# A change to a kernel

A Trainium2 kernel in raw Bass. Each change is traced through the code before it is run; then its result is given, and at the end why.

## The inputs

From the reference program:

~~~python
D_MODEL = 1024
BATCH = 1
SEQ = 1024
DEPTH = 1
DEC_BATCH = 1
DEC_SEQ = 64
PAST_LEN = 2048
CHUNK = 64
D_SSM = 512
SSM_GROUP = 16
N_GROUPS = D_SSM // SSM_GROUP
N_STATE = 64
N_HEADS = 8
N_KV_HEADS = 2
HEAD_DIM = 64
D_ATTN = N_HEADS * HEAD_DIM
KV_GROUP = N_HEADS // N_KV_HEADS
ROPE_DIM = HEAD_DIM // 4
ROPE_THETA = 500000.0
IDX_HEADS = 8
IDX_DIM = 64
TOPK_KEYS = 256
Q_BLOCK = 64
N_EXPERTS = 64
MOE_TOPK = 6
D_EXPERT = 256
D_SHARED = 256
ROUTED_SCALE = 2.5
MOE_BLOCK = 128
LN_EPS = 1e-5
ALPHA = (2 * DEPTH) ** 0.25
BETA = (8 * DEPTH) ** -0.25
IN_WIDTHS = (D_SSM, D_ATTN, N_KV_HEADS * HEAD_DIM, N_KV_HEADS * HEAD_DIM,
             IDX_HEADS * IDX_DIM, IDX_DIM, IDX_HEADS, 2 * D_MODEL)
IN_SPLITS = tuple(int(s) for s in np.cumsum(IN_WIDTHS)[:-1])
D_IN = sum(IN_WIDTHS)
kernel_name = "hybrid_s5_dsa_moe_stream_step"
~~~

The reference program's inputs, by name, type and shape:

~~~text
x_prompt: float32 [1, 1024, 1024]
x_sample: float32 [1, 64, 1024]
cache_k: float32 [1, 1, 2048, 2, 64]
cache_v: float32 [1, 1, 2048, 2, 64]
cache_idx_k: float32 [1, 1, 2048, 64]
state_ssm_re: float32 [1, 1, 32, 64]
state_ssm_im: float32 [1, 1, 32, 64]
w_in: float32 [1, 1024, 3912]
ssm_a_re: float32 [1, 32, 64]
ssm_a_im: float32 [1, 32, 64]
ssm_log_dt: float32 [1, 32]
ssm_b_re: float32 [1, 32, 64, 16]
ssm_b_im: float32 [1, 32, 64, 16]
ssm_c_re: float32 [1, 32, 16, 64]
ssm_c_im: float32 [1, 32, 16, 64]
ssm_d: float32 [1, 512]
w_glu: float32 [1, 512, 2048]
w_attn_proj: float32 [1, 512, 1024]
w_out: float32 [1, 1024, 1024]
ln1_g: float32 [1, 1024]
ln1_b: float32 [1, 1024]
w_router: float32 [1, 1024, 64]
router_bias: float32 [1, 64]
w_exp_gu: float32 [1, 64, 1024, 512]
w_exp_down: float32 [1, 64, 256, 1024]
w_sh_gu: float32 [1, 1024, 512]
w_sh_down: float32 [1, 256, 1024]
ln2_g: float32 [1, 1024]
ln2_b: float32 [1, 1024]
~~~

## The kernel

This version passes the check below. Parts that the changes do not touch are left out, as marked.

~~~python
from contextlib import ExitStack
import numpy as np
import concourse.bass as bass
from concourse import mybir
F32, I32, U32 = mybir.dt.float32, mybir.dt.int32, mybir.dt.uint32
ALU, ACT, AX = mybir.AluOpType, mybir.ActivationFunctionType, mybir.AxisListType
P = 128
DM = 1024
SEQ, DEC, PAST = 1024, 64, 2048
T = SEQ + DEC
NT = 9
DK = DM // P
HD, NH, NKV = 64, 8, 2
# ... lines 14 to 39 left out
MASK_AT = [sum(keys(j)[1] for j in range(i)) for i in range(NT)]
MASK_W = sum(keys(j)[1] for j in range(NT))
TOK_CHUNKS = [(0, 384), (384, 384), (768, 320)]
CHOOSING = list(range(2, NT))
class Banks:
    def __init__(self):
        self.fills, self.turn, self.at, self.counts, self.reader = [0] * 8, {}, {}, {}, [None] * 8
    def take(self, key, reader, pool, n, value, signals):
# ... lines 48 to 50 left out
        before = [self.reader[b] for b in range(first, first + n)]
        self.at[key] = (first, self.fills[first:first + n])
        if value is None:
            value = self.counts[reader] = self.counts.get(reader, 0) + 1
        for b in range(first, first + n):
            self.reader[b] = (reader, value)
            self.fills[b] += signals
        return first, before
def layer_program(nc, a, out):
    banks = Banks()
    with ExitStack() as ctx:
# ... lines 62 to 177 left out
        mv = sb("mv", [P, 2])
        lst = sb("lst", [P, 4])
        rsc = sb("rsc", [P, 2, NE])
        rbias = sb("rbias", [P, NE])
        v8 = sb("v8", [P, 8])
        i8 = sb("i8", [P, 8], U32)
        idx = sb("idx", [P, NT, 8])
        gate = sb("gate", [P, NT, 8])
        sel = sb("sel", [P, 2, NE])
        cum = sb("cum", [P, NE])
        slot = sb("slot", [P, NT, 8])
        slot_i = sb("slot_i", [P, NT, 8], I32)
        sblk = sb("sblk", [P, NT, 8])
        sin_ = sb("sin_", [P, NT, 8])
        tokid = sb("tokid", [P, NT])
        tab = sb("tab", [P, 2, NBP])
        tid = [sb(f"tid{u}", [P, 1], I32) for u in range(2)]
        bexp = sb("bexp", [P, 4])
        bexp_i = sb("bexp_i", [P, 1], I32)
        brow = sb("brow", [1, P], I32)
        npair = sb("npair", [1, 8])
        npair_i = sb("npair_i", [1, 8], I32)
        full = [sem(f"bank_full{b}") for b in range(8)]
        dve_step = sem("dve_step")
        pool_step = sem("pool_step")
        S = {}
        def s(name):
            if name not in S:
                S[name] = sem(name)
            return S[name]
        def bank(key, j=0):
            f, c = banks.at[key]
            return psum[:, f + j, :]
        def quad(key, n=P):
            return bank(key)[:, 0:4 * P].rearrange("p (q n) -> p q n", q=4)[:, :, 0:n]
        def await_bank(eng, key, j=0):
            f, c = banks.at[key]
            eng.wait_ge(full[f + j], c[j] + 1)
        def take_turned_probs(eng, move, n, q):
            i, _ = ATT[n]
            r, gq = rows(i), group_no[n, q]
            g0, gn = key_groups(i)[q]
            if gq >= 2:
                eng.wait_ge(s("pT_used"), gq - 1)
            w = key_tiles(i)[g0][1]
            await_bank(eng, ("p", n, q))
            move(pT[0:w, gq % 2, :].rearrange("p (c n) -> p c n", c=4)[:, 0:2 * gn, 0:r],
                 quad(("p", n, q), r)[0:w, 0:2 * gn, :]).then_inc(s("pT_ready"), 1)
        block = ctx.enter_context(nc.Block())
        planned_in = lambda i: range(max(0, 11 * (i - 3)), max(0, min(NT * MK, 11 * (i - 2))))
        score_keys = lambda i: [(i, a0, n0) for a0, n0 in split(keys(i)[1], 512)]
        X_PARTS = ((0, 1), (1, 2), (2, 5), (5, NT - 1), (NT - 1, NT))
        x_part = lambda i: next(f"x_loaded{a0}" for a0, a1 in X_PARTS if a0 <= i < a1)
        ATT = [(i, hp_) for i in range(NT) for hp_ in range(NH // 2)]
        key_tiles = lambda i: split(keys(i)[1], P)
        key_groups = lambda i: split(len(key_tiles(i)), 2)
        group_no = {}
        for n, (i, _) in enumerate(ATT):
            for q in range(len(key_groups(i))):
                group_no[n, q] = len(group_no)
        PROMPT, SAMPLE = range(4 * (NT - 1)), range(4 * (NT - 1), 4 * NT)
        EARLY, LATE = [(d, c) for d in range(DK) for c in range(2)], [(d, 2) for d in range(DK)]
        STEPS = EARLY + LATE
        step_no = {dc: m for m, dc in enumerate(STEPS)}
        WAPS = [("early", d) for d in range(DK)] + [("late", d) for d in range(DK)]
        CLEARED = split(NBP - NE, -(-(NBP - NE) // (DK // 2)))
        def ahead(n):
            return n - 2 if ATT[n][0] < NT - 1 else n - 1
        def probs_at(n):
            return pr[n % 3] if ATT[n][0] < NT - 1 else pr_s[n % 2]
        score_no = {}
        for i in CHOOSING:
            for _, c0, w in score_keys(i):
                for h in range(NH):
                    score_no[i, c0, h] = len(score_no)
        @block.tensor
        def _(pe):
            def claim(key, reader, value=None, pool=tuple(range(8)), n=1, signals=1):
                first, before = banks.take(key, reader, pool, n, value, signals)
                for name, v in {b for b in before if b}:
                    pe.wait_ge(s(name), v)
                return first
            def filled(ins, key, j=0):
                ins.then_inc(full[banks.at[key][0] + j], 1)
            mm, tr = pe.matmul, pe.transpose
            pe.wait_ge(s("constants"), 8)
            for i in range(NT):
                r = rows(i)
                pe.wait_ge(s(x_part(i)), 16)
                for half in range(2):
                    b = claim(("x", i, half), "xT_ready")
                    for q in range(4):
                        k = 4 * half + q
                        last = tr(psum[:, b, q * P:q * P + r], xin[i][0:r, k::DK], ident[0:r, 0:r])
                    filled(last, ("x", i, half))
            pe.wait_ge(s("param_rows"), 1)
            b = claim("par", "par_ready")
            filled(tr(psum[:, b, 0:80], pst[0:80, :], ident[0:80, 0:80]), "par")
            pe.wait_ge(s("xT_ready"), 2 * NT)
            pe.wait_ge(s("w_u_loaded"), 16)
            for t in range(BL):
                if t == 4:
                    pe.wait_ge(s("c_loaded"), 16 * 32)
                    b = claim("c", "c_turned")
                    for n in range(4):
                        last = tr(psum[:, b, n * P:(n + 1) * P], cst[:, n // 2, n % 2, :], ident[:])
                    filled(last, "c")
                b = claim(("u", t), "u2_ready")
                for k in range(DK):
                    last = mm(psum[:, b, :], xT[:, k, t:SEQ:BL], w_u[:, k, :], start=k == 0, stop=k == DK - 1)
                filled(last, ("u", t))
            b = claim("u_s", "u64_ready")
# ... lines 290 to 293 left out
            for q4 in range(8):
                b = claim(("ut", q4), "uT_ready")
# ... lines 296 to 300 left out
            b = claim("uts", "uT_ready")
# ... lines 302 to 306 left out
            for q4 in range(8):
                b = claim(("bt", q4), "bopT_ready")
# ... lines 309 to 315 left out
            for gp in range(GP):
                b = claim(("b", gp), "b_ready")
# ... lines 318 to 324 left out
            for q4 in range(4):
                for e in range(2):
                    claim(("k", q4, e), "k_ready")
# ... lines 328 to 336 left out
            def z_index(i):
# ... lines 338 to 340 left out
                for key, c0, n in (("iq", 0, 512), ("ik", 512, 72)):
                    b = claim((key, i), "zi_ready", i + 1)
# ... lines 343 to 346 left out
            def turn_index(i):
                r = rows(i)
                pe.wait_ge(s("zi_roped"), i + 1)
                b = claim(("ikT", i), "ikT_ready")
                filled(tr(psum[:, b, 0:r], zi[0:r, i % 2, 512:640], ident[0:r, 0:r]), ("ikT", i))
                if i in CHOOSING:
                    b = claim(("iqT", i), "iqT_ready")
# ... lines 354 to 356 left out
            def scores(i):
# ... lines 358 to 362 left out
                for _, c0, n in score_keys(i):
                    for h in range(NH):
                        b = claim(("s", i, c0, h), "rel_ready")
# ... lines 366 to 370 left out
            for i in range(NT):
# ... lines 372 to 376 left out
                if i == 7:
                    pe.wait_ge(s("cik_loaded"), 32)
                    for q4 in range(4):
                        b = claim(("cik", q4), "cik_ready")
# ... lines 381 to 387 left out
            for sample in (1, 0):
                r, j0 = (NJS, NJ + 1) if sample else (NJ, 0)
                o = lambda gp, e: psum[0:r, banks.at["y", sample, gp // 4, e][0], gp % 4 * P:(gp % 4 + 1) * P]
                for gp in range(GP):
                    for e in range(2):
                        if gp % 4 == 0:
                            claim(("y", sample, gp // 4, e), "y2s_ready" if sample else "y_ready")
# ... lines 395 to 406 left out
            b = claim("hst", "states_ready")
# ... lines 408 to 410 left out
            for t in range(BL):
                b = claim(("yt", t), "yT_ready")
# ... lines 413 to 416 left out
            b = claim("yts", "yT_ready")
# ... lines 418 to 420 left out
            for d in range(DK):
                pe.wait_ge(s(f"wgs_loaded{d % 2}"), 48 * (d // 2 + 1))
                for c, (t0, n) in enumerate(TOK_CHUNKS):
                    for key, w0, src, nk in (("gs", 0, xT, DK), ("glu", 12, yT, 4), ("val", 8, yT, 4)):
                        if key == "glu" and d == 0 and c == 0:
                            pe.wait_ge(s("yT_ready"), 9)
                        b = claim((key, d, c), "val_used" if key == "val" else "sg_ready")
# ... lines 428 to 431 left out
            def z_qkv(i):
# ... lines 433 to 435 left out
                for key, c0, n in (("q", 0, 512), ("kv", 512, 256)):
                    b = claim((key, i), "zq_ready", i + 1)
                    for k in range(DK):
                        last = mm(psum[0:r, b, 0:n], xT[:, k, tok(i)], w_q[:, k, c0:c0 + n],
                                  start=k == 0, stop=k == DK - 1)
                    filled(last, (key, i))
            def turn_qkv(i):
                r = rows(i)
                pe.wait_ge(s("zq_roped"), i + 1)
                b = claim(("qT", i), "qT_ready")
                for q in range(4):
                    last = tr(psum[:, b, q * P:q * P + r], zq[0:r, i % 2, q * P:(q + 1) * P], ident[0:r, 0:r])
                filled(last, ("qT", i))
                b = claim(("kT", i), "qT_ready")
                for q in range(2):
                    last = tr(psum[:, b, q * P:q * P + r], kdup[0:r, i % 2, q * P:(q + 1) * P], ident[0:r, 0:r])
                filled(last, ("kT", i))
            def turn_cached(j):
                pe.wait_ge(s(f"ck_loaded{j % 4}"), 32 * (j // 4 + 1))
                b = claim(("ck", j), "ckT_ready")
                for q in range(2):
                    last = tr(psum[:, b, q * P:(q + 1) * P], ckd[:, j % 4, q * P:(q + 1) * P], ident[:])
                filled(last, ("ck", j))
            for i in range(NT):
                z_qkv(i)
                if i > 0:
                    turn_qkv(i - 1)
                    turn_cached(2 * i - 2)
                    turn_cached(2 * i - 1)
            turn_qkv(NT - 1)
            LOGITS, TURNED, OUTS = (0, 1, 2, 3), (4, 5), (6, 7)
            def logits(n):
                i, hp_ = ATT[n]
                r = rows(i)
                if n == 0:
                    pe.wait_ge(s("qT_ready"), 2 * NT)
                    pe.wait_ge(s("ckT_ready"), 16)
                    pe.wait_ge(s("cv_loaded"), 16)
                for c0, m in split(keys(i)[1], 512):
                    for e in range(2):
                        b = claim(("l", n, c0, e), "masked", pool=LOGITS)
                        k0 = keys(i)[0] + c0
                        filled(mm(psum[0:r, b, 0:m], qT[e * 64:(e + 1) * 64, hp_, tok(i)],
                                  kT[e * 64:(e + 1) * 64, hp_ // 2, k0:k0 + m], start=True, stop=True),
                               ("l", n, c0, e))
            def turn_probs(n, q):
                i, _ = ATT[n]
                r = rows(i)
                if q == 0:
                    pe.wait_ge(s("probs"), 2 * (n + 1))
                b = claim(("p", n, q), "pT_ready", pool=TURNED)
                g0, gn = key_groups(i)[q]
                for c in range(gn):
                    k0, w = key_tiles(i)[g0 + c]
                    for e in range(2):
                        last = tr(psum[0:w, b, (2 * c + e) * P:(2 * c + e) * P + r], probs_at(n)[0:r, e, k0:k0 + w],
                                  ident[0:r, 0:r])
                filled(last, ("p", n, q))
            def values(n, q):
                i, hp_ = ATT[n]
                r, nk = rows(i), keys(i)[1]
                if n % 2 == 0 and q == 0:
                    claim(("o", n // 2), "aT_ready", pool=OUTS)
                b = banks.at[("o", n // 2)][0]
                gq = group_no[n, q]
                g0, gn = key_groups(i)[q]
                pe.wait_ge(s("pT_ready"), gq + 1)
                for c in range(gn):
                    k0, w = key_tiles(i)[g0 + c]
                    v0 = k0 // P + (8 if i == NT - 1 else 0)
                    for e in range(2):
                        o = psum[e * 64:(e + 1) * 64, b, (n % 2) * P:(n % 2) * P + r]
                        last = mm(o, v_tm[0:w, v0, (hp_ // 2) * HD:(hp_ // 2 + 1) * HD],
                                  pT[0:w, gq % 2, (2 * c + e) * P:(2 * c + e) * P + r],
                                  start=k0 == 0, stop=k0 + w == nk)
                last.then_inc(s("pT_used"), 1)
            def sums(n):
                r, b = rows(ATT[n][0]), banks.at[("o", n // 2)][0]
                pe.wait_ge(s("rinv_ready"), n + 1)
                for e in range(2):
                    last = mm(psum[e * 64:(e + 1) * 64, b, (2 + n % 2) * P:(2 + n % 2) * P + r],
                              rinv[0:r, n % 4, e:e + 1].broadcast_to([r, HD]), ident[0:r, 0:r],
                              start=True, stop=True)
                if n % 2:
                    filled(last, ("o", n // 2))
            def attend(ns):
                first = [n for n in ns if ahead(n) < ns[0]]
                for n in first:
                    logits(n)
                groups = [(n, q) for n, q in group_no if n in ns]
                for m, (n, q) in enumerate(groups):
                    for n2 in (n + 1, n + 2):
                        if q == 0 and n2 in ns and n2 not in first and ahead(n2) == n:
                            logits(n2)
                    turn_probs(n, q)
                    if m > 0:
                        values(*groups[m - 1])
                        if q == 0 and n - 2 >= ns[0]:
                            sums(n - 2)
                values(*groups[-1])
                for n in ns[-2:]:
                    sums(n)
            def gate_attention(steps):
                for d, c in steps:
                    t0, n = TOK_CHUNKS[c]
                    w = WAPS.index(("late" if c == 2 else "early", d))
                    pe.wait_ge(s(f"wap_loaded{w % 2}"), 32 * (w // 2 + 1))
                    for key, w0, src, nk in (("ga", 0, xT, DK), ("ao", 8, aT, 4)):
                        b = claim((key, d, c), "sga_ready" if key == "ga" else "ao_used")
                        for k in range(nk):
                            last = mm(psum[:, b, 0:n], wap[:, w % 2, w0 + k, :], src[:, k, t0:t0 + n],
                                      start=k == 0, stop=k == nk - 1)
                        filled(last, (key, d, c))
            attend(PROMPT)
            pe.wait_ge(s("aT_ready"), len(PROMPT) // 2)
            gate_attention(EARLY)
            attend(SAMPLE)
            pe.wait_ge(s("aT_ready"), len(ATT) // 2)
            gate_attention(LATE)
            SIX = (0, 1, 2, 3, 4, 5)
            def project(i):
                r = rows(i)
                claim(("wo", i), "res_ready", n=2, pool=SIX)
# ... lines 559 to 563 left out
            def turn_x1(i):
                r = rows(i)
                pe.wait_ge(s("x1_ready"), i + 1)
                for half in range(2):
                    b = claim(("x1", i, half), "x1T_ready", pool=SIX)
# ... lines 569 to 571 left out
            def project_x1(i, key, w, n, reader):
                r = rows(i)
                b = claim((key, i), reader, pool=SIX)
# ... lines 575 to 577 left out
            def rank(i):
                r = rows(i)
                pe.wait_ge(s("sel_ready"), i + 1)
                b = claim(("rk", i), "rk_ready", pool=SIX)
# ... lines 582 to 585 left out
            def turn_hidden(i):
                r = rows(i)
                pe.wait_ge(s("hsh_ready"), i + 1)
                b = claim(("ht", i), "hshT_ready", pool=SIX)
# ... lines 590 to 592 left out
            def shared_down(i):
                r = rows(i)
                pe.wait_ge(s("hshT_ready"), i + 1)
                claim(("sd", i), "base_ready", n=2, pool=SIX)
# ... lines 597 to 603 left out
            def shared_up(i):
                b = claim(("sg", i), "hsh_ready", pool=(6 + i,) if i < 2 else SIX)
# ... lines 606 to 623 left out
            for i in range(NT + 1):
                if 2 <= i < NT:
                    shared_up(i)
                if i == 0:
                    pe.wait_ge(s("cum_ready"), NT)
                    b = claim("cnt", "blocks_planned", 1, pool=SIX)
                    filled(mm(psum[:, b, 0:NE], ones[:], cum[:], start=True, stop=True), "cnt")
                else:
                    turn_hidden(i - 1)
                    for m in planned_in(i - 1):
                        if m == 0:
                            claim("tab", "tab_ready", pool=(6,))
# ... lines 636 to 689 left out
        def _(sp):
# ... lines 691 to 747 left out
            for q, key in enumerate(("hre_s", "him_s")):
                ld(out[key][0, 0].rearrange("(q e) n -> q (e n)", e=2), hst[0:16, 2 + q, :], "h_stored")
            def load_wgs(d):
                if d >= 2:
                    await_bank(sp, ("val", d - 2, 2))
                u, c = d % 2, slice(d * P, (d + 1) * P)
                ld(wgs[:, u, 0:8, :], by_chunk(w_in[:, 1864 + d * P:1864 + (d + 1) * P]), f"wgs_loaded{u}")
                ld(wgs[:, u, 8:12, :], w_glu[:, c].rearrange("(k p) f -> p k f", p=P), f"wgs_loaded{u}")
                ld(wgs[:, u, 12:16, :], w_glu[:, DM + d * P:DM + (d + 1) * P].rearrange("(k p) f -> p k f", p=P),
                   f"wgs_loaded{u}")
            load_wgs(0)
            load_wgs(1)
            sp.wait_ge(s("yT_ready"), 9)
            ld(w_q, by_chunk(w_in[:, 512:1280]), "w_q_loaded")
            ld(v_tm[:, 8:24, :], a["cache_v"][0, 0].rearrange("(j p) h d -> p j (h d)", p=P), "cv_loaded")
            for d in range(2, DK):
                load_wgs(d)
            ck = a["cache_k"][0, 0].rearrange("(j p) h d -> j p h d", p=P)
            def load_cached(j):
                if j >= 4:
                    await_bank(sp, ("ck", j - 4))
                for rep in range(2):
                    ld(ckd[:, j % 4, :].rearrange("p (h r d) -> p h r d", h=2, r=2)[:, :, rep, :], ck[j],
                       f"ck_loaded{j % 4}")
            for j in range(4):
                load_cached(j)
            for i in range(NT):
                r = rows(i)
                if 2 <= i < NT - 1:
                    load_cached(2 * i)
                    load_cached(2 * i + 1)
                sp.wait_ge(s("zq_roped"), i + 1)
                kd, vd = (out["k_p"][0, 0, tok(i)], out["v_p"][0, 0, tok(i)]) if i < NT - 1 else \
                    (out["k_s"][0, 0], out["v_s"][0, 0])
                ld(kd.rearrange("t h d -> t (h d)"), zq[0:r, i % 2, 512:640], f"k_stored{i % 2}")
                ld(vd.rearrange("t h d -> t (h d)"), v_tm[0:r, i if i < NT - 1 else 24, :], "v_stored")
            w_ap = a["w_attn_proj"][0]
            def load_wap(w):
                part_, d = WAPS[w]
                if w >= 2:
                    before, d0 = WAPS[w - 2]
                    await_bank(sp, ("ao", d0, 2 if before == "late" else 1))
                ld(wap[:, w % 2, 0:8, :], by_chunk(w_in[:, 2888 + d * P:2888 + (d + 1) * P]), f"wap_loaded{w % 2}")
                ld(wap[:, w % 2, 8:12, :], w_ap[:, d * P:(d + 1) * P].rearrange("(k p) f -> p k f", p=P),
                   f"wap_loaded{w % 2}")
            sp.wait_ge(s("masked"), 2 * sum(len(split(keys(ATT[n][0])[1], 512)) for n in PROMPT))
            for w in range(DK):
                load_wap(w)
            sp.wait_ge(s("pT_ready"), group_no[len(ATT) - 2, len(key_groups(NT - 1)) - 1] + 1)
            load_wap(DK)
            load_wap(DK + 1)
            sp.wait_ge(s("aT_ready"), len(ATT) // 2)
            ld(w_o, a["w_out"][0].rearrange("(k p) f -> p k f", p=P), "w_o_loaded")
            sp.wait_ge(s("v_stored"), 16 * NT)
            ld(w_sd, a["w_sh_down"][0].rearrange("(p k) f -> p k f", k=2), "w_s_loaded")
            for w in range(DK + 2, 2 * DK):
                load_wap(w)
            def load_xre(i):
                if i >= 2:
                    sp.wait_ge(s("normed"), i - 1)
                src = a["x_prompt"][0, tok(i), :] if i < NT - 1 else a["x_sample"][0]
                ld(xre[0:rows(i), i % 2, :], src, f"xre_loaded{i % 2}")
            sp.wait_ge(s("mixed_ready"), 3 * DK)
            load_xre(0)
            load_xre(1)
            for q, name in enumerate(("ln1_g", "ln1_b")):
                ld(ln1[:, q, :], a[name].broadcast_to([P, DM]), "ln1_loaded")
            ld(w_sg, by_chunk(a["w_sh_gu"][0]), "w_s_loaded")
            ld(w_r, by_chunk(a["w_router"][0]), "w_s_loaded")
            ld(rbias[:], a["router_bias"].broadcast_to([P, NE]), "w_s_loaded")
            for i in range(NT):
                if i >= 2:
                    load_xre(i)
                sp.wait_ge(s("x1_ready"), i + 1)
                ld(x1_d[tok(i), :], x1[0:rows(i), i, :], "x1_stored")
            sp.wait_ge(s("blocks_planned"), 3)
            ld(blk_d, bexp_i[:], "blk_stored")
            sp.wait_ge(s("blk_stored"), 16)
            ld(brow[:], blk_d.rearrange("p a -> a p"), "blk_stored")
            sp.wait_ge(s("blk_stored"), 32)
            sp.wait_ge(s("blocks_planned"), 2)
            last_pair = sp.value_load(npair_i[0:1, 1:2], min_val=NE // 2 - 1, max_val=NBP // 2 - 1)
            def expert(n):
                return sp.value_load(brow[0:1, bass.ds(n, 1)], min_val=0, max_val=NE - 1)
            def load_gu(e, u):
                ld(ewg[u], a["w_exp_gu"][0, bass.ds(e, 1)].rearrange("a (p k) f -> (a p) k f", k=DK), f"ewg_loaded{u}")
            def load_dn(e, u):
                ld(ewd[u], a["w_exp_down"][0, bass.ds(e, 1)].rearrange("a (p k) f -> (a p) k f", k=2),
                   f"ewd_loaded{u}")
            for u in range(2):
                e = expert(u)
                load_gu(e, u)
                load_dn(e, u)
            sp.wait_ge(s("egu_full"), 1)
            load_gu(expert(2), 0)
            with sp.Fori(0, last_pair) as ip:
                for u in range(2):
# ... lines 845 to 998 left out
        def _(act):
# ... lines 1000 to 1004 left out
            for i in range(NT):
                for half in range(2):
                    take(("x", i, half), xT[:, 4 * half:4 * half + 4, tok(i)], quad(("x", i, half), rows(i)), "xT_ready")
# ... lines 1008 to 1019 left out
            for q4 in range(8):
                take(("ut", q4), uT[:, 4 * q4:4 * q4 + 4, 0:NJ], quad(("ut", q4)), "uT_ready")
# ... lines 1022 to 1024 left out
            for q4 in range(8):
                take(("bt", q4), bopT_flat[:, 4 * q4:4 * q4 + 4, :], quad(("bt", q4)), "bopT_ready")
# ... lines 1027 to 1030 left out
            for q4 in range(4):
                for e in range(2):
                    b = ("k", q4, e)
                    take(b, kpad[:, 8 * q4 + e:8 * q4 + e + 7:2, 7:15, :].rearrange("p g l o -> p g (l o)"),
                         quad(b)[0:GC], "k_ready")
# ... lines 1036 to 1047 left out
            def take_turned(i):
# ... lines 1049 to 1051 left out
                if i in CHOOSING:
                    take(("iqT", i), iqT[:, :, (i - 2) * P:(i - 2) * P + r], quad(("iqT", i), r), "iqT_ready")
# ... lines 1054 to 1084 left out
            for t in range(BL):
                take(("yt", t), yT[:, :, t:SEQ:BL], quad(("yt", t)), "yT_ready")
# ... lines 1087 to 1092 left out
                    for q, key in enumerate(("gs", "glu")):
                        take((key, d, c), sg[:, 2 * (m % 2) + q, 0:n], bank((key, d, c))[:, 0:n], "sg_ready",
                             ACT.Sigmoid)
                    m += 1
                if d == 0:
                    act.wait_ge(s("zeros_ready"), 1)
                b0, nb = CLEARED[d // 2]
                j = slice(d % 2 * 512, d % 2 * 512 + 512)
                act.dma_start(slots_d[(NE + b0) * P:(NE + b0 + nb) * P, j].rearrange("(b p) f -> p b f", p=P),
                              zeros.unsqueeze(1).broadcast_to([P, nb, 512])).then_inc(s("slots_cleared"), 16)
            def take_qkv(i):
                r, z = rows(i), zq[0:rows(i), i % 2, :]
                if i >= 2:
                    await_bank(act, ("qT", i - 2))
                    act.wait_ge(s(f"k_stored{i % 2}"), 16 * (i // 2))
                await_bank(act, ("q", i))
                f(z[:, 0:512], bank(("q", i))[0:r, :])
                await_bank(act, ("kv", i))
                f(z[:, 512:640], bank(("kv", i))[0:r, 0:128])
                f(v_tm[0:r, i if i < NT - 1 else 24, :], bank(("kv", i))[0:r, 128:256]).then_inc(s("zq_ready"), 1)
            def take_qk_turned(i):
                r = rows(i)
                if i == 0:
                    act.wait_ge(s("sg_used"), 3 * DK)
                k0 = i * P if i < NT - 1 else SEQ + PAST
                take(("qT", i), qT[:, :, tok(i)], quad(("qT", i), r), "qT_ready")
                take(("kT", i), kT[:, :, k0:k0 + r], quad(("kT", i), r)[:, 0:2, :], "qT_ready")
            for i in range(NT):
                take_qkv(i)
                if i > 0:
                    take_qk_turned(i - 1)
                    for j in (2 * i - 2, 2 * i - 1):
                        take(("ck", j), kT[:, :, SEQ + j * P:SEQ + (j + 1) * P], quad(("ck", j))[:, 0:2, :],
                             "ckT_ready")
            take_qk_turned(NT - 1)
            def soften(n, e):
                i, _ = ATT[n]
                r, nk = rows(i), keys(i)[1]
                act.wait_ge(s("nbias_ready"), n + 1)
                p = probs_at(n)[0:r, e, 0:nk]
                f(p, p, ACT.Exp, bias=nbias[0:r, n % 2, e:e + 1], scale=HD ** -0.5,
                  accum_out=rsum[0:r, n % 2, e:e + 1]).then_inc(s("probs"), 1)
            def attend(ns):
                for e in range(2):
# ... lines 1137 to 1146 stand in the diff
                    m, n = step_no[d, c], TOK_CHUNKS[c][1]
                    if m >= 4:
                        act.wait_ge(s("mixed_ready"), m - 3)
                    take(("ga", d, c), sga[:, m % 4, 0:n], bank(("ga", d, c))[:, 0:n], "sga_ready", ACT.Sigmoid)
            attend(PROMPT)
            gate_attention(EARLY)
            attend(SAMPLE)
            gate_attention(LATE)
            def norm(i):
                r = rows(i)
                act.wait_ge(s("var_ready"), i + 1)
                f(lst[0:r, 1:2], lst[0:r, 0:1], ACT.Sqrt).then_inc(s("std_ready"), 1)
                act.wait_ge(s("rstd_ready"), i + 1)
                f(x1[0:r, i, :], xre[0:r, i % 2, :], ACT.Identity, bias=lst[0:r, 3:4],
                  scale=lst[0:r, 2:3]).then_inc(s("normed"), 1)
            def after_norm(i):
                r = rows(i)
                if i >= 2:
                    act.wait_ge(s("sel_ready"), i - 1)
                take(("r", i), rsc[0:r, i % 2, :], bank(("r", i))[0:r, 0:NE], "rsc_ready", ACT.Sigmoid)
            for i in range(NT + 2):
                if 0 <= i - 1 < NT:
                    for half in range(2):
                        key = ("x1", i - 1, half)
                        take(key, x1T[:, 4 * half:4 * half + 4, tok(i - 1)], quad(key, rows(i - 1)), "x1T_ready")
                if i < NT:
                    norm(i)
                if 0 <= i - 1 < NT:
                    after_norm(i - 1)
            for i in range(NT + 1):
                if i < NT:
                    await_bank(act, ("sg", i))
                    if i >= 2:
                        await_bank(act, ("ht", i - 2))
                    f(hsh[0:rows(i), i % 2, :], bank(("sg", i))[0:rows(i), 0:DE], ACT.Silu
                      ).then_inc(s("silu_ready"), 1)
                if i > 0:
                    r = rows(i - 1)
                    take(("ht", i - 1), hshT[:, (i - 1) % 2, :].rearrange("p (k n) -> p k n", k=2)[:, :, 0:r],
                         quad(("ht", i - 1), r)[:, 0:2, :], "hshT_ready")
            act.wait_ge(s("blocks_planned"), 2)
            last_pair = act.value_load(npair_i[0:1, 1:2], min_val=NE // 2 - 1, max_val=NBP // 2 - 1)
            def half_rows(u, blocks):
                act.wait_ge(s("xg_turned0"), blocks)
# ... lines 1191 to 1235 left out
        def _(dve):
# ... lines 1237 to 1306 left out
                    tt(t1[:, o].rearrange("p (g c) -> p g c", c=GC), w[0], bbar[:, part_, :, :], ALU.mult)
                    last = tt(t2[:, o].rearrange("p (g c) -> p g c", c=GC), w[1], bbar[:, 1 - part_, :, :], ALU.mult)
                step(last)
                v = [x[:, 0:2048].rearrange("p (t g c) -> p g t c", t=BL, g=GP) for x in (t1, t2)]
                step(tt(ba[:, part_, :, :, :], v[0], v[1], ALU.add if part_ else ALU.subtract))
            dve.memset(slot[:], 0.0).then_inc(s("s5_operators"), 1)
            dve.wait_ge(s("c_turned"), 1)
            w = [pw[:, q_, :, :].rearrange("p k g -> p g k").unsqueeze(3).broadcast_to([P, GP, 9, GC])
                 for q_ in range(2)]
            c_ = [craw[:, q_, :, :].unsqueeze(2).broadcast_to([P, GP, 9, GC]) for q_ in range(2)]
            v = [x.rearrange("p (g k c) -> p g k c", g=GP, k=9) for x in (t1, t2)]
            tt(v[0], w[0], c_[0], ALU.mult)
            step(tt(v[1], w[1], c_[1], ALU.mult))
            step(tt(ca[:, 0, :, :, :], v[0], v[1], ALU.subtract))
            tt(v[0], w[0], c_[1], ALU.mult)
            step(tt(v[1], w[1], c_[0], ALU.mult))
            step(stt(ca[:, 1, :, :, :].rearrange("p g k c -> p (g k c)"), t1, -1.0, t2, ALU.mult, ALU.subtract))
            dve.memset(cum[:], 0.0).then_inc(s("s5_operators"), 1)
            await_bank(dve, ("b", GP - 1))
            dve.memset(kpad[:, :, 0:7, :], 0.0)
            dve.wait_ge(s("d_loaded"), 16)
            dve.wait_ge(s("constants"), 8)
            skip = t1[0:GC, 0:512].rearrange("c (g o) -> c g o", o=GC)
            step(tt(skip, ident[0:GC, 0:GC].unsqueeze(1).broadcast_to([GC, NG, GC]),
                    dsk[:].unsqueeze(2).broadcast_to([GC, NG, GC]), ALU.mult))
            dve.wait_ge(s("k_ready"), 8)
            tt(kpad[:, :, 7, :], kpad[:, :, 7, :], skip, ALU.add).then_inc(s("s5_operators"), 1)
            dve.wait_ge(s("s5_operators"), 4)
            step(dve.memset(mk[:, 0:MASK_AT[2]], 0.0))
            for i in range(2):
                e = MASK_AT[i] + keys(i)[1]
                step(dve.memset(mk[0:64, e - 64:e], HID))
            mask_step = {0: steps[0], 1: steps[0]}
            def add_scores(i):
                r = rows(i)
                for _, c0, n in score_keys(i):
                    o = mk[0:r, MASK_AT[i] + c0:MASK_AT[i] + c0 + n]
                    for h in range(NH):
                        m = score_no[i, c0, h]
                        w, x = iws[0:r, i, h:h + 1], rel[0:r, m % 4, 0:n]
                        dve.wait_ge(s("rel_ready"), m + 1)
                        if h == 0:
                            ins = ts(o, x, w, None, ALU.mult)
                        else:
# ... lines 1351 to 1357 stand in the diff
                    e = MASK_AT[i] + keys(i)[1]
                    step(dve.memset(mk[0:64, e - 64:e], HID))
            at_round, owed = [0], [0.0]
            def choose(us):
                owed[0] += us
                while owed[0] > 0 and at_round[0] < len(CHOOSING) * TOPK // 8:
                    i, r_ = CHOOSING[at_round[0] // (TOPK // 8)], at_round[0] % (TOPK // 8)
                    r, n = rows(i), keys(i)[1]
                    sc = mk[0:r, MASK_AT[i]:MASK_AT[i] + n]
                    step(dve.max(best[0:r, :], sc))
                    step(dve.match_replace(sc, best[0:r, :], sc, TAKEN))
                    if r_ == TOPK // 8 - 1:
                        step(ts(sc, sc, TAKEN / 2, HID, ALU.is_gt, ALU.mult))
# ... lines 1371 to 1377 stand in the diff
                    await_bank(dve, ("cik", 3))
                    dve.memset(zeros, 0.0).then_inc(s("zeros_ready"), 1)
                add_scores(i)
            choose(CHOOSE_AFTER_SCORES)
            m = 0
            for d in range(DK):
                for c, (t0, n) in enumerate(TOK_CHUNKS):
                    dve.wait_ge(s("sg_ready"), 2 * m + 2)
                    await_bank(dve, ("val", d, c))
                    v_ = sg[:, 2 * (m % 2), 0:n]
                    tt(v_, bank(("val", d, c))[:, 0:n], v_, ALU.mult).then_inc(s("val_used"), 1)
                    choose(CHOOSE_GLU if m < 3 * DK - 2 else 0)
                    m += 1
            choose(CHOOSE_QKV)
            maskings = [0]
            def mask(n):
                i, _ = ATT[n]
                r, p = rows(i), probs_at(n)
                dve.wait_ge(dve_step, mask_step[i])
                chunks = split(keys(i)[1], 512)
                for q, (c0, w) in enumerate(chunks):
                    for e in range(2):
                        key = ("l", n, c0, e)
                        await_bank(dve, key)
                        dve.tensor_tensor_reduce(out=p[0:r, e, c0:c0 + w], in0=bank(key)[0:r, 0:w],
                                                 in1=mk[0:r, MASK_AT[i] + c0:MASK_AT[i] + c0 + w], scale=1.0,
                                                 scalar=TAKEN, op0=ALU.add, op1=ALU.max,
                                                 accum_out=mx[0:r, n % 2, e, q:q + 1]).then_inc(s("masked"), 1)
                        maskings[0] += 1
                dve.wait_ge(s("masked"), maskings[0])
                top = mx[0:r, n % 2, :, 0]
                if len(chunks) > 1:
                    top = mx1[0:r, :]
                    step(dve.reduce_max(top, mx[0:r, n % 2, :, 0:len(chunks)], AX.X))
                ts(nbias[0:r, n % 2, :], top, -HD ** -0.5, None, ALU.mult).then_inc(s("nbias_ready"), 1)
            def take_values(m):
                i, hp_ = ATT[2 * m]
                if m == 0:
                    dve.wait_ge(s("slots_cleared"), 16 * DK)
                    dve.wait_ge(s("h_stored"), 64)
                    dve.wait_ge(s("k_stored0"), 16 * 5)
                    dve.wait_ge(s("k_stored1"), 16 * 4)
                await_bank(dve, ("o", m))
                v, o = quad(("o", m), rows(i)), aT[:, hp_:hp_ + 2, tok(i)]
                step(dve.tensor_copy(o, v[:, 2:4, :]))
                tt(o, v[:, 0:2, :], o, ALU.mult).then_inc(s("aT_ready"), 1)
            def attend(ns):
                mask(ns[0])
                mask(ns[1])
                for n in ns:
                    r = rows(ATT[n][0])
                    dve.wait_ge(s("probs"), 2 * n + 2)
                    dve.reciprocal(rinv[0:r, n % 4, :], rsum[0:r, n % 2, :]).then_inc(s("rinv_ready"), 1)
                    if n % 2 and n - 3 >= ns[0]:
                        take_values((n - 3) // 2)
                    if n + 2 in ns:
                        mask(n + 2)
                    if CHOOSE_ATTENTION.get(ATT[n][0]):
                        choose(CHOOSE_ATTENTION[ATT[n][0]])
                take_values(ns[-1] // 2)
            def attend_sample():
                mask(SAMPLE[0])
                for n in SAMPLE:
                    r = rows(NT - 1)
                    if n + 1 in SAMPLE:
# ... lines 1443 to 1449 stand in the diff
            def gate_attention(steps):
                for d, c in steps:
                    m, n = step_no[d, c], TOK_CHUNKS[c][1]
                    dve.wait_ge(s("sga_ready"), m + 1)
                    await_bank(dve, ("ao", d, c))
                    v_ = sga[:, m % 4, 0:n]
                    tt(v_, bank(("ao", d, c))[:, 0:n], v_, ALU.mult).then_inc(s("ao_used"), 1)
                    if c < 2:
                        choose(CHOOSE_GATES)
            attend(PROMPT)
            gate_attention(EARLY)
            choose(1e9)
            dve.wait_ge(s("mixed_ready"), len(EARLY))
            attend_sample()
            gate_attention(LATE)
            def statistics(x, r, n):
                if n > 0:
                    dve.wait_ge(s("normed"), n)
                for q_ in range(2):
                    last = dve.bn_stats(stats[0:r, q_, :], x[:, q_ * 512:(q_ + 1) * 512])
                step(last)
                step(dve.bn_aggr(mv[0:r, :], stats[0:r, :, :].rearrange("p a b -> p (a b)")))
                ts(lst[0:r, 0:1], mv[0:r, 1:2], EPS, None, ALU.add).then_inc(s("var_ready"), 1)
                dve.wait_ge(s("std_ready"), n + 1)
                step(dve.reciprocal(lst[0:r, 2:3], lst[0:r, 1:2]))
                stt(lst[0:r, 3:4], mv[0:r, 0:1], -1.0, lst[0:r, 2:3], ALU.mult,
                    ALU.mult).then_inc(s("rstd_ready"), 1)
            def residual(i):
                r = rows(i)
                dve.wait_ge(s(f"xre_loaded{i % 2}"), 16 * (i // 2 + 1))
                f0 = banks.at[("wo", i)][0]
                for j in range(2):
                    await_bank(dve, ("wo", i), j)
                x = xre[0:r, i % 2, :]
                stt(x, x, ALPHA, psum[0:r, f0:f0 + 2, :].rearrange("p b n -> p (b n)"), ALU.mult,
                    ALU.add).then_inc(s("res_ready"), 1)
                dve.wait_ge(s("res_ready"), i + 1)
                statistics(x, r, i)
            def expert_match(i):
                r = rows(i)
                step(tt(oh[0:r], iota64[0:r, 0:NE].unsqueeze(1).broadcast_to([r, MK, NE]),
                        idx[0:r, i, 0:MK].unsqueeze(2).broadcast_to([r, MK, NE]), ALU.is_equal))
            def route(i):
                r = rows(i)
                sc = rsc[0:r, i % 2, :]
# ... lines 1495 to 1669 left out
~~~

## The check

Each version is built for the chip and then run in the instruction-level simulator with its race detector on. The run must end, and the outputs must be finite and agree with the reference within bounds. A version can fail by a data race, a semaphore race, a deadlock, NaN or inf, wrong values, a read of memory that it has not written, or a refusal by the build. The simulator fills memory that was never written with NaN and refuses most reads of bytes that still belong to an earlier tile. The race detector takes semaphore waits and drains, with what follows from them, as order. Queue order serves between TensorE's matmuls and transposes, except in the row-tile case below; on another engine it does not order a compute instruction's write after an earlier compute instruction's read, whatever the distance. It also counts as data races, when nothing orders them, two engines on one PSUM bank and 32-partition quadrant, reads included; two matmuls from different row tiles of one tiling mode into one bank and quadrant; and two Pool instructions in which different Q7 cores both read or both write the same 16 partitions, the cores being counted from each operand's start partition. A wait on an engine's compute instruction covers its earlier compute instructions. Most reads of SBUF or PSUM bytes last written under another tensor's name are refused, padding included.

## Change 1, to the kernel above

~~~diff
--- before.py
+++ after.py
@@ -1137,10 +1137,10 @@
                     soften(ns[0], e)
                 for n, q in group_no:
                     if n in ns:
-                        if ns is PROMPT:
+                        if ns is PROMPT or q < 2:
                             take_turned_probs(act, f, n, q)
                         for e in range(2):
-                            if n + 1 in ns and q == min(e, len(key_groups(ATT[n][0])) - 1):
+                            if n + 1 in ns and q == (min(e, len(key_groups(ATT[n][0])) - 1) if ns is PROMPT else 1):
                                 soften(n + 1, e)
             def gate_attention(steps):
                 for d, c in steps:
@@ -1351,7 +1351,7 @@
                             dve.wait_ge(s("rel_used"), m)
                             ins = stt(o, x, w, o, ALU.mult, ALU.add)
                         ins.then_inc(s("rel_used"), 1)
-                    if i > 2:
+                    if 2 < i < 7:
                         choose(0.8)
                 dve.wait_ge(s("rel_used"), m + 1)
                 if i < NT - 1:
@@ -1371,7 +1371,7 @@
                         mask_step[i] = steps[0]
                     at_round[0] += 1
                     owed[0] -= 2 * (n / 960 + 0.07)
-            CHOOSE_AFTER_SCORES, CHOOSE_GLU, CHOOSE_QKV, CHOOSE_GATES = 60, 8.5, 84, 7.1
+            CHOOSE_AFTER_SCORES, CHOOSE_GLU, CHOOSE_QKV, CHOOSE_GATES = 55, 8.3, 82, 7.1
             CHOOSE_ATTENTION = {5: 1, 6: 2, 7: 3}
             for i in CHOOSING:
                 if i == NT - 1:
@@ -1443,7 +1443,7 @@
                         mask(n + 1)
                     dve.wait_ge(s("probs"), 2 * n + 2)
                     dve.reciprocal(rinv[0:r, n % 4, :], rsum[0:r, n % 2, :]).then_inc(s("rinv_ready"), 1)
-                    for q in range(len(key_groups(NT - 1))):
+                    for q in range(2, len(key_groups(NT - 1))):
                         take_turned_probs(dve, dve.tensor_copy, n, q)
                 for m in (-2, -1):
                     take_values(len(ATT) // 2 + m)
~~~

### Trace

1. Hunks in order.
   - ACT `attend`: ACT now also calls `take_turned_probs` for sample groups with q < 2. For the sample, both `soften(n + 1, e)` calls move to q == 1. Touched: pT, PSUM banks 4 and 5, `pT_ready`, `pT_used`, `probs`, pr_s.
   - `add_scores`: `choose(0.8)` only for 2 < i < 7. Touched: mk, best, `dve_step`.
   - Constants: 60/8.5/84 become 55/8.3/82.
   - DVE `attend_sample`: its takes start at q = 2. Touched: the same pT halves, banks and semaphores as the first hunk.

2. Group numbers. The sample has 2048 + 64 = 2112 keys, so 17 tiles and 9 groups, q = 0..8. If prompt tile i has i + 1 key tiles, the groups are 1,1,2,2,3,3,4,4 = 20, times 4 head pairs = 80. Sample groups are then 80..115. For n = 32, ACT takes 80 and 81 and DVE takes 82..88. For n = 33, ACT takes 89 and 90 and DVE takes 91..97. The last, n = 35, has 107 and 108 on ACT and 109..115 on DVE. Coverage is complete, with no group taken twice.

3. Does moving `soften` hang anything? `soften(n + 1, e)` waits `nbias_ready` >= n + 2, from `mask(n + 1)`, which DVE issues before its reciprocal and takes of n. That mask needs `logits(n + 1)`; `ahead(n + 1)` is n in the sample, so PE issues them at q == 0 of n, before `turn_probs(n, 0)`. ACT's takes of q = 0 and 1 need turned banks, and `values` needs those takes. For n = 32, group 81 follows turn(81), and DVE then takes 82. No cycle appears. For n = 35, `n + 1 in ns` is false, so no soften.

4. Is pr_s[(n + 1) % 2] still free when `mask(n + 1)` writes it? Its last readers are the transposes of n - 1. DVE awaited bank ("p", n - 1, 8) in its previous trip, and that fill comes after all the transposes of n - 1. This order holds. rsum[n % 2] is rewritten by `soften(n + 2)`, after `nbias_ready` n + 3, which follows `reciprocal(n)` on DVE; the wait on `mask(n + 2)` covers that earlier instruction.

5. Operands: ACT reads PSUM and writes SBUF in fp32 through `f`, as for the prompt, so this is legal. The two banks in TURNED alternate, and ACT on one with DVE on the other does not collide.

6. Do the budgets still finish the masks? Round cost is 2*(n/960 + 0.07), with 32 rounds per tile. Tiles 2..7 cost about 30.1 + 38.6 + 47.1 + 55.7 + 64.2 + 72.8 = 308.5. Before attention the credit is 7 chunks * 0.8 = 5.6, plus 55, plus 22 * 8.3 = 182.6, plus 82, about 325. So `mask_step[7]` exists. Tile 8 is completed by `choose(1e9)` before `attend_sample()`. Less early choosing cannot reach an unscored tile sooner.

7. Is `pT_ready` still one ordered count? PE's `values` waits `pT_ready` >= gq + 1, assuming increments in group order. Take group 82 (DVE) against 81 (ACT). DVE for 82 waits `pT_used` >= 81, so values(80) is done, and awaits the bank filled by turn(82).
   - PE's order is turn(81), values(80), turn(82), values(81). The claim for turn(82) waits only on the reader of bank 4's previous use, group 80: `pT_ready` >= 81.
   - Nothing in that chain requires ACT's take of 81. DVE's earlier `probs` >= 66 wait covers softens of n = 32, which ACT issued before its takes.
   - So both increments of `pT_ready` can be outstanding at count 81.

8. Consequence: values(81) waits `pT_ready` >= 82. DVE's increment for 82 can meet it while ACT is still writing pT half 1 for 81. PE could then read stale probabilities. The claim for turn(83) also waits 82 and could overwrite the bank ACT is still reading.

9. Does the reverse boundary close? Group 88 is DVE's and 89 ACT's. ACT waits `pT_used` >= 88, meaning values(87) done, and awaits bank ("p", 33, 0), whose claim needs only `pT_ready` >= 88. DVE's take of 88 is not required, so the count is ambiguous here as well. Within one engine's run (82..88) queue completion keeps increments in order. In the former code all sample takes sat on DVE, and the prompt-to-sample switch was separated by `aT_ready` and the gate phase.

10. Ranking. The unordered increments by ACT and DVE on `pT_ready` exist on every schedule, starting at groups 81/82. The actual pT or bank data race depends on ACT being late. No deadlock, build or space fault was found. The forecast is a semaphore race on `pT_ready`, with a data race as the next possibility.

Verdict before the run: it fails with a semaphore race (chance of passing: 4 in 100).

### Result

The version failed with a semaphore race.

~~~text
SemaphoreRace: DVE (I-10622) increments semaphore 161:pT_ready from 82 to 83 and is not ordered after PE (I-3423)'s wait for it >= 82, which can be met by Activation (I-8223) (incremented it to 82) and also by this update: on hardware the wait may pass after either.
~~~

## Trying a fix

Steps 7 and 8 found this fault. DVE (I-10622), raising `pT_ready` from 82 to 83, is group 82's take; Activation (I-8223) is group 81's; PE (I-3423) waits in `values` for 82. Each handover, step 9's included, needs the earlier taker's increment awaited.

~~~diff
--- before.py
+++ after.py
@@ -220,4 +220,6 @@
             if gq >= 2:
                 eng.wait_ge(s("pT_used"), gq - 1)
+            if i == NT - 1 and q in (0, 2):
+                eng.wait_ge(s("pT_ready"), gq)
             w = key_tiles(i)[g0][1]
             await_bank(eng, ("p", n, q))
~~~

DVE's take of 82 now follows ACT's increment to 82, and ACT's take of 89 follows DVE's to 89, likewise at later boundaries. Each increment therefore follows those that PE's wait counts. No cycle appears: an earlier take never needs a later one, and `mask(n + 1)` precedes DVE's takes of n. SP's wait for 107 is covered at group 107. The main risk is a hidden race in left-out lines. Chance of passing: 88 in 100.

The patched version passed the check.

The run confirms that the two waits close the race in the simulator; the patched version was not run on a chip. It cures the fault: the later taker now waits for the earlier increment. It gives up the overlap of those two moves. "Each handover, step 9's included" is too broad: 88/89 and 97/98 were ordered, 106/107 not. The message's PE wait is only likely the one in `values`; turn(83)'s claim likely asks for 82 too.

## Why change 1 failed

The rule that decides the case is the one behind the message: an increment that a wait did not count, and by which the wait could also be met in place of one that it counted, must be ordered after that wait, or after the increments that it counted. In the kernel before the change DVE made every sample increment of `pT_ready`, so one engine's order kept that count.

A chip could be harmed (not run). The Trainium skill says the engines run independently, joined only by semaphores. PE could read `pT` half 1 before ACT fills it, or turn(83) could write the bank ACT still reads, a PSUM collision.

The trace in hindsight. The forecast was right, by the right cause. Steps 7 and 8 decided it.

Step 1 is false in "both `soften(n + 1, e)` calls move to q == 1": the old test gave q = 0 for e = 0 and q = 1 for e = 1, so only e = 0 moves.

Steps 5 and 7 rested on left-out lines for the alternation of banks 4 and 5, and step 2 on an assumed key count per prompt tile; the message's 82 and 83 fit its 80 prompt groups.

Step 9 is false for 88 and 89. Before turn(89) PE issues `logits(34)`, whose ten claims on the four `LOGITS` banks must wait for some of `mask(34)`'s own `masked` increments, and DVE issues `mask(34)` after its take of 88. So DVE's increment for 88 is ordered before ACT's for 89. The reverse handover is open only at 106 and 107, where no `logits` call stands between turn(106) and turn(107). The patched version's wait at q = 0 closes that one and adds no new order at 88 and 89.

To carry over. When part of a loop's work moves to another engine that increments the same semaphore, check at each handover that the second engine's increment is ordered after the waits meant for the first, or after the increments that those waits count; otherwise add that order or give each engine its own count.
